# A change to a kernel

A Trainium2 kernel in raw Bass. Each change is traced through the code before it is run; then its result is given, and at the end why.

## The inputs

From the reference program:

~~~python
D_MODEL = 1024
BATCH = 1
SEQ = 512
DEPTH = 1
D_CONV = D_MODEL
CONV_WIDTH = 3
HEAD_DIM = 64
N_HEADS = D_MODEL // HEAD_DIM
N_KV_HEADS = N_HEADS // 8
GROUP = N_HEADS // N_KV_HEADS
WINDOW = 128
BLOCK = 128
N_BUCKETS = 32
MAX_DISTANCE = 128
D_FF = 4 * D_MODEL
EPS = 1e-6
NEG_INF = -1e30
Q_COLS = N_HEADS * HEAD_DIM
KV_COLS = N_KV_HEADS * HEAD_DIM
IN_COLS = 3 * D_CONV + Q_COLS + 2 * KV_COLS + 2 * D_MODEL
SPLITS = (D_CONV, 2 * D_CONV, 3 * D_CONV,
          3 * D_CONV + Q_COLS,
          3 * D_CONV + Q_COLS + KV_COLS,
          3 * D_CONV + Q_COLS + 2 * KV_COLS,
          3 * D_CONV + Q_COLS + 2 * KV_COLS + D_MODEL)
kernel_name = "hybrid_conv_swa_gated_block"
_drawn_inputs = setup_inputs
def setup_inputs(seed: int = 0) -> dict:
    key = jax.random.key(seed)
    ks = jax.random.split(key, 14)
    f32 = jnp.float32
    nrm = lambda k, shape, scale: jax.random.normal(k, shape, f32) * scale
    return {
        "x": nrm(ks[0], (BATCH, SEQ, D_MODEL), 1.0),
        "attn_norm_g": 1.0 + nrm(ks[1], (DEPTH, D_MODEL), 0.05),
        "w_in": nrm(ks[2], (DEPTH, D_MODEL, IN_COLS), D_MODEL ** -0.5),
        "conv_w": nrm(ks[3], (DEPTH, CONV_WIDTH, D_CONV), CONV_WIDTH ** -0.5),
        "w_conv_out": nrm(ks[4], (DEPTH, D_CONV, D_MODEL), D_CONV ** -0.5),
        "attn_sinks": nrm(ks[5], (DEPTH, N_HEADS), 0.5),
        "rel_bias": nrm(ks[6], (N_BUCKETS, N_HEADS), 0.5),
        "w_attn_out": nrm(ks[7], (DEPTH, Q_COLS, D_MODEL), Q_COLS ** -0.5),
        "w_o": nrm(ks[8], (DEPTH, D_MODEL, D_MODEL), D_MODEL ** -0.5),
        "mlp_norm_g": 1.0 + nrm(ks[9], (DEPTH, D_MODEL), 0.05),
        "w_up": nrm(ks[10], (DEPTH, D_MODEL, D_FF), D_MODEL ** -0.5),
        "w_down": nrm(ks[11], (DEPTH, D_FF, D_MODEL), D_FF ** -0.5),
        "final_norm_g": 1.0 + nrm(ks[12], (D_MODEL,), 0.05),
    }
def setup_inputs(seed=0):
    import zlib
    import numpy as np
    out = dict(_drawn_inputs(seed))
    spreads = {}
    factors = {'attn_sinks': 8.0}
    for name, (base, spread) in spreads.items():
        noise = np.random.default_rng([zlib.crc32(name.encode()), seed]).standard_normal(out[name].shape)
        drawn = base * np.exp(spread * noise) if base else spread * noise
        out[name] = __import__('jax').numpy.asarray(drawn.astype(out[name].dtype))
    for name, factor in factors.items():
        out[name] = (out[name] * factor).astype(out[name].dtype)
    return out
~~~

## The kernel

This version passes the check below. Parts that the changes do not touch are left out, as marked.

~~~python
from contextlib import ExitStack
import numpy as np
import concourse.bass as bass
from concourse import mybir
F32 = mybir.dt.float32
F32R = mybir.dt.float32r
ALU = mybir.AluOpType
ACT = mybir.ActivationFunctionType
P = 128
D = 1024
T = 512
KT = D // P
TB = T // P
HEADS, KV, HD = 16, 2, 64
QUADS = 4
WINDOW, BUCKETS, MAX_DIST = 128, 32, 128
FF = 4 * D
EPS, NEG = 1e-6, -1e30
SCALE = HD ** -0.5
COL_B, COL_C, COL_X, COL_Q = 0, D, 2 * D, 3 * D
COL_KV = 4 * D
COL_GC = COL_KV + 2 * KV * HD
COL_GA = COL_GC + D
SC = 256
S_KV = 0
S_MIX = 1
S_OUT = S_MIX + 3 * 4
STAGES = 13
GC, GA, CO, AO, WO = range(5)
M1, N2, M6, M5, M7, M3, N4 = range(7)
# ... lines 31 to 38 stand in the diff
    exact = BUCKETS // 2
    ratio = np.log(np.maximum(n, exact).astype(np.float32) / exact) / np.log(MAX_DIST / exact)
    large = np.minimum(exact + (ratio * (BUCKETS - exact)).astype(np.int32), BUCKETS - 1)
    return np.where(n < exact, n, large)
def weight_slot(s):
    if s == S_KV:
        return 0
    return (1, 0, 2)[(s - S_MIX) % 3]
def raw_slot(c):
    if c < 2 * S_MIX:
        return 2 + c
    return (c - 2 * S_MIX) % 3
def raw_uses(c):
    return sum(raw_slot(x) == raw_slot(c) for x in range(c + 1))
# ... lines 53 to 77 left out
    before = [m for m in range(n) if slots[m] == slots[n]]
# ... lines 79 to 104 left out
        self.reg, self.first, self.end = reg, first, end
# ... lines 106 to 114 left out
def index(it):
    return it if isinstance(it, int) else it.reg
def first_of(it):
    return it if isinstance(it, int) else it.first
def build(nc, x, attn_norm_g, w_in, conv_w, w_conv_out, attn_sinks, rel_bias, w_attn_out, w_o,
          mlp_norm_g, w_up, w_down, final_norm_g, out):
    ctx = ExitStack()
    with ctx:
# ... lines 123 to 144 left out
        xn = place("xn", [P, TB, D], offset=one_at)
        mixed = place("mixed", [P, KT, T], offset=one_at)
        hid = place("hid", [P, KT, T], offset=one_at)
        res = place("res", [P, TB, D], offset=one_at + 4 * KT * T)
# ... lines 149 to 170 left out
        gfin = place("gfin", [P, D], offset=ty_at)
# ... lines 172 to 195 left out
        q_raw = {i: place(f"q_raw{i}", [P, 2048], offset=o) for i, o in q_at.items() if i != N4}
        q_raw[N4] = q_raw[M6]
# ... lines 198 to 212 left out
        rms = place("rms", [P, 2, TB])
# ... lines 214 to 216 left out
        rms3 = place("rms3", [P, 3, TB])
# ... lines 218 to 226 left out
        pair = [ctx.enter_context(nc.psum_tensor(f"pair{i}", [P, 2, T], F32)) for i in range(4)]
        bank = [pair[i // 2][:, i % 2, :] for i in range(8)]
# ... lines 229 to 233 left out
        B_KV, B_TILE = 2, 2
        Q_REGION = {N2: 0, M5: 2, M3: 2}
        def sem(name):
            return ctx.enter_context(nc.semaphore(name))
# ... lines 238 to 244 left out
        free_act = [sem(f"free_act{j}") for j in range(2)]
        free_dve = [sem(f"free_dve{j}") for j in range(2)]
        ident_step, zeroed, ext_step = sem("ident_step"), sem("zeroed"), sem("ext_step")
        par_t, par_ready = sem("par_t"), sem("par_ready")
        sq_done, rms_step, xn_ready, xt_ready = sem("sq_done"), sem("rms_step"), sem("xn_ready"), sem("xt_ready")
        h_hi, h_ready = sem("h_hi"), sem("h_ready")
# ... lines 251 to 258 stand in the diff
        k_hi, vt_done, v_ready, conv1 = sem("k_hi"), sem("vt_done"), sem("v_ready"), sem("conv1")
        qs_hi, qs_ready, vs_hi, vs_ready = sem("qs_hi"), sem("qs_ready"), sem("vs_hi"), sem("vs_ready")
# ... lines 261 to 287 left out
        gained, gained_late = sem("gained"), sem("gained_late")
        out_early, out_late = [sem(f"out_early{b}") for b in range(TB)], sem("out_late")
# ... lines 290 to 298 left out
        def cols(start, size):
            return bass.ds(start, size)
# ... lines 301 to 361 left out
        def _(sp):
# ... lines 363 to 375 left out
            def q_weights(kh, nh, k0, n):
                return w_in.rearrange("(k p) n -> p k n", p=P)[:, cols(4 * kh + k0, n), cols(COL_Q + 512 * nh, 512)]
            def load_x(b):
                sp.dma_start(xn[:, b, :], x[b * P:(b + 1) * P, :]).then_inc(x_in[b], 16)
            def load_q_half(i, kh, e, done):
                sp.dma_start(q_raw[i][:, 1024 * e:1024 * e + 1024].rearrange("p (k n) -> p k n", k=2),
                             q_weights(kh, 0, 2 * e, 2)).then_inc(done, 16)
            def load_q(i, kh, nh, done):
                sp.dma_start(q_raw[i][:, :].rearrange("p (k n) -> p k n", k=4), q_weights(kh, nh, 0, 4)).then_inc(done, 16)
# ... lines 385 to 390 left out
            load_q_half(N2, 1, 0, q_b21[0])
            load_q_half(N2, 1, 1, q_b21[1])
# ... lines 393 to 404 stand in the diff
            sp.wait_ge(q_prod, 8)
            band = bass.AP(bias_rows, 0, [[1, P], [3 * P, HEADS], [1, 2 * P]])
            sp.dma_start(bias[:, :, :], band).then_inc(bias_in, 16)
            sp.wait_ge(q_prod, 12)
            for n in range(4):
                if n:
                    load_t(S_MIX, 3, n, w_in, n * SC + COL_C)
                load_t(S_MIX + 1, 3, n, w_in, n * SC + COL_X)
                load_t(S_MIX + 2, 3, n, w_in, n * SC + COL_B)
# ... lines 414 to 417 left out
            def load_sum(k):
                for part, t in enumerate(gate_part(HS[k])):
# ... lines 420 to 433 left out
            wait_strip(sp, S_MIX + 9)
            load_block(GC, 0, 0)
            wait_strip(sp, S_MIX + 10)
# ... lines 437 to 470 left out
            sp.dma_start(gfin[:, :], bass.AP(final_norm_g.tensor, 0, [[0, P], [1, D]])).then_inc(gfin_in, 16)
            def store(eng, b, ch):
                eng.dma_start(out[rows_of(b), 512 * ch:512 * ch + 512],
                              res[:, b, 512 * ch:512 * ch + 512]).then_inc(out_done, 16)
            for b, late in ((0, 1), (0, 0), (1, 1), (1, 0), (2, 1), (2, 0), (3, 1)):
# ... lines 476 to 478 left out
                else:
                    sp.wait_ge(out_early[b], 1)
# ... lines 481 to 483 left out
        def _(pool):
# ... lines 485 to 494 left out
            def add_q(i, kh, nh, done):
                pool.dma_start(q_raw[i][:, :].rearrange("p (k n) -> p k n", k=4),
                               w_in.rearrange("(k p) n -> p k n", p=P)[:, cols(4 * kh, 4), cols(COL_Q + 512 * nh, 512)],
                               accum_op=ALU.add).then_inc(done, 16)
            g.memset(ext[:, :], NEG).then_inc(ext_step, 1)
            pool.wait_ge(q_t3_base, 16)
            add_q(M7, 1, 1, q_t3_in)
# ... lines 502 to 504 left out
            for b in range(BUCKETS):
                dist = np.flatnonzero(bucket == b)
                m0, n = 2 * P - 1 - int(dist[-1]), len(dist)
# ... lines 508 to 515 stand in the diff
                for part, t in enumerate((hs_hi[k], hs_lo[k])):
                    pool.dma_start(h_sums[k, part, :, :], f32(t[:, :, :]).rearrange("p k n -> p (k n)")
                                   ).then_inc(hs_out, 16)
            store_sum(M6)
            pool.wait_ge(q_low, 5)
            add_q(N4, 1, 0, q_t4_in)
# ... lines 522 to 524 left out
            def mask(n, qd):
                for part, done in enumerate((pt_hi, pt_ready)):
# ... lines 527 to 529 left out
            def add_t3(s):
                pool.wait_ge(b12_in, 16 * s) if s else pool.wait_ge(t3_base, 16)
                if s == GA:
                    pool.wait_ge(hs_in[HS.index(M7)], 32)
                pool.dma_start(home_rows(home_of(s, "T3")), weights(s, 1, 1), accum_op=ALU.add).then_inc(t3_in, 16)
# ... lines 535 to 538 left out
            def t1_second(s):
                pool.wait_ge(t1_base, 16 * (s + 1))
                pool.dma_start(home_rows(home_of(s, "T1")), weights(s, 0, 1), accum_op=ALU.add).then_inc(t1_in, 16)
# ... lines 542 to 547 left out
            wait_strip(pool, S_MIX + 10)
# ... lines 549 to 560 left out
            def gain(b):
                pool.wait_ge(ss3_ready, b + 1)
                ch = early(b)
                r = res[:, b, 512 * ch:512 * ch + 512]
                g.tensor_tensor(r, r, gfin[:, 512 * ch:512 * ch + 512], ALU.mult).then_inc(gained, 1)
# ... lines 566 to 570 left out
        def _(pe):
            mm = nc.tensor.matmul
            def transposed_strip(s, step, it, t, tstep, rhs, hooks={}):
                first = first_of(it)
                w = wgt[weight_slot(s + step * first)][:, :, :].rearrange("p c (k n) -> p c k n", k=KT)
                quarters = [(j, e) for j in range(2) for e in range(2)]
                for q, (j, e) in enumerate(quarters):
# ... lines 578 to 583 left out
                    for k in range(4 * e, 4 * e + 4):
                        half = cols(j * P, P)
# ... lines 586 to 608 left out
            def transpose_probs(n, qd):
                wait(pe, p_ready, 4 * n + (qd + 1))
                wait(pe, pt_ready, 4 * n + qd)
                for i in range(4):
                    c = 2 * (i % 2) + i // 2
                    last = nc.tensor.transpose(bank[B_PT][:, c * P:(c + 1) * P], pr[:, qd % 2, i, P:2 * P], ident[:, :])
                last.then_inc(t_ready, 1)
            def values(n, qd):
# ... lines 617 to 622 left out
                for e, (kb, part) in enumerate(steps):
                    if e == 2:
                        wait(pe, pt_masked, 8 * n + (2 * qd - 6))
                    last = mm(bank[B_PV][:, :], vs[:, kb, kg, :, :].rearrange("p a d -> p (a d)"), pt[:, part, kb, :],
# ... lines 627 to 637 stand in the diff
                        last.then_inc(xt_ready, 1)
            def idle_transposes(n):
                for _ in range(n):
                    nc.tensor.transpose(bank[KT - 2][:, 3 * P:T], ident[:, :], ident[:, :])
            pe.wait_ge(ident_step, 3)
            idle_transposes(25)
            pe.wait_ge(rows_in, 16 * 3)
# ... lines 645 to 651 stand in the diff
                if i in HS:
                    ahi, alo = hs_hi[HS.index(i)][:, :, :], hs_lo[HS.index(i)][:, :, :]
# ... lines 654 to 656 left out
                for kind in range(3):
# ... lines 658 to 677 left out
                    for k, f in order:
                        if i in (M6, M5) and kind == 0 and (k, f) == (2, 0):
                            pe.wait_ge(q_high, {M6: 8, M5: 10}[i])
                        if early_ and k + 1 > seen:
                            seen = k + 1
                            if kind == 0:
                                pe.wait_ge(h_hi, 4 * at_ + k + 1)
                                pe.wait_ge(q_high, k + 1 if i == M1 else 4 + k // 2 + 1)
                            elif kind == 1:
                                pe.wait_ge(h_ready, 4 * at_ + k + 1)
                            elif k % 2 == 0:
                                pe.wait_ge(q_low, 2 * at_ + k // 2 + 1)
# ... lines 690 to 696 left out
            def late_transposes():
                pe.wait_ge(h_ready, 8)
                x_transposes(2)
                x_transposes(3)
            def kv_strip():
                w = wgt[weight_slot(S_KV)][:, :, :].rearrange("p c (k n) -> p c k n", k=KT)
# ... lines 703 to 715 stand in the diff
                        last = mm(acc, wl, h[:, 0, k, :], start=False, stop=end)
                    last.then_inc(half_ready[j], 1)
# ... lines 718 to 721 left out
            def value_transposes():
                pe.wait_ge(free_act[0], 1)
                pe.wait_ge(free_dve[1], 1)
                for b in range(TB):
                    last = nc.tensor.transpose(bank[B_VT][:, b * P:(b + 1) * P], ty[:, 1, b * P:(b + 1) * P],
                                               ident[:, :])
                last.then_inc(vt_done, 1)
            q_product(M6)
# ... lines 730 to 736 stand in the diff
            q_product(N4)
            pe.wait_ge(q_c11, 1)
            def mixer_block(n, it, before):
                def on(f, m, qd):
# ... lines 741 to 746 stand in the diff
                    0: ([on(values, before, 3)] if prev else []) + [on(scores, n, 1)],
                    2: [on(transpose_probs, n, 0)],
                    3: [on(scores, n, 2)]})
                transposed_strip(S_MIX + 2, 3, it, S_MIX + 2, 3, h, hooks={
# ... lines 751 to 758 left out
            def residual_transposes(i, j, r):
                for k in range(4):
                    for b in range(2):
                        last = nc.tensor.transpose(four(r)[:, k, b * P:(b + 1) * P],
                                                   res[:, 2 * i + b, 512 * j + k * P:512 * j + (k + 1) * P], ident[:, :])
# ... lines 764 to 809 left out
            def product(s, i, fresh, between={}):
# ... lines 811 to 820 left out
                for at_, (b, kind) in enumerate(order):
                    if n == 0 and kind == 0:
                        pe.wait_ge(free_dve[b], frees("D", b, S_OUT - 1))
# ... lines 824 to 827 left out
                    if b == 0:
                        if kind == 0:
# ... lines 830 to 834 left out
                            elif i in HS:
                                pe.wait_ge(hs_in[HS.index(i)], 32)
# ... lines 837 to 945 left out
        def _(act):
# ... lines 947 to 961 left out
            act.dma_start(prow[0:KT, :], attn_norm_g.rearrange("a (k p) -> (a k) p", p=P)).then_inc(rows_in, 16)
            act.dma_start(prow[KT:2 * KT, :], mlp_norm_g.rearrange("a (k p) -> (a k) p", p=P)).then_inc(rows_in, 16)
            act.dma_start(prow[2 * KT:5 * KT, :], conv_w.rearrange("a t (k p) -> (a t k) p", p=P)).then_inc(rows_in, 16)
            act.wait_ge(ident_step, 2)
            a(rms[:, 0, 0:1], eps[:, :], ACT.Sqrt)
            def root(b):
                act.wait_ge(x_in[b], 16)
                n = SQUARED[b]
                a(ta[:, :, :].rearrange("p a n -> p (a n)")[:, 0:n], xn[:, b, 0:n], ACT.Square,
                  accum_out=ssq[:, b:b + 1]).then_inc(sq_done, 1)
                act.wait_ge(sq_done, b + 1)
                if n < D:
                    act.wait_ge(share_done, b + 1)
                a(rms[:, 0, b:b + 1], ssq[:, b:b + 1], ACT.Sqrt, bias=share[:, b:b + 1] if n < D else eps[:, :],
                  scale=1.0 / D).then_inc(root_done, 1)
            def q_high_half(i, e):
                act.wait_ge((q_b11 if i == M1 else q_b21)[e], 16)
                n = 512 if i == M1 else 1024
# ... lines 980 to 986 stand in the diff
            def q_high_t2():
                act.wait_ge(q_prod, 2)
                for e in range(2):
                    c = cols(1024 * e, 1024)
                    act.wait_ge(q_t2, e + 1)
                    a(q_hi[0][:, c], q_raw[M6][:, c], ACT.Copy).then_inc(q_high, 1)
            def q_high_part(i):
                at_ = Q_ORDER.index(i)
                act.wait_ge({M7: q_t3_in, M3: q_b22, N4: q_t4_in}[i], 16)
# ... lines 996 to 1013 stand in the diff
            q_high_half(M1, 1)
# ... lines 1015 to 1035 stand in the diff
                a(hs_hi[k][:, :, :], hs_sum[k][:, :, :], ACT.Copy).then_inc(hs_split, 1)
            def q_copy(i, j, of, done, scale=1.0):
                act.wait_ge(q_prod, 2 * Q_ORDER.index(of) + 2)
# ... lines 1039 to 1044 left out
            a(ty[:, 1, :], bank[B_KV][:, :], ACT.Copy).then_inc(free_act[0], 1)
# ... lines 1046 to 1050 left out
            q_copy(0, 1, M6, q_c12_base, -1.0)
# ... lines 1052 to 1064 left out
            act.wait_ge(q_c12, 1)
            act.wait_ge(q_c22, 1)
            def stage_queries(n):
                wait(act, qk_ready, 4 * n)
                act.wait_ge(free_dve[1], frees("D", 1, S_MIX - 1))
                act.wait_ge(free_act[0], frees("A", 0, S_MIX - 1))
                for par in range(2):
                    half = slice(HD * par, HD * par + HD)
                    a(qs[half, :, par, ::-1], qa[half, :, cols(n * P, P)], ACT.Copy).then_inc(qs_hi, 1)
# ... lines 1074 to 1086 left out
            def probs_hi(n, qd):
                wait(act, pv_ready, 4 * n + qd)
                wait(act, t_ready, 4 * n + (qd + 1))
                a(pt[:, 0, 1, :], bank[B_PT][:, :], ACT.Copy).then_inc(pt_hi, 1)
            def lo_share(n, qd):
                wait(act, pv_ready, 4 * n + (qd + 1))
                a(pv_low[:, :], bank[B_PV][HD:2 * HD, :], ACT.Copy).then_inc(low_out, 1)
            def high_part(s, i):
                n, name = unit(s, i), MOVING[i]
                if name in ("T2", "T4"):
                    act.wait_ge(t_sum, 2 * s + ("T2", "T4").index(name) + 1)
# ... lines 1098 to 1100 left out
                if n == 0:
                    wait_strip(act, S_MIX + 9)
# ... lines 1103 to 1107 left out
            def mixer_block(n, it, before):
# ... lines 1109 to 1114 left out
                for j in range(2):
                    act.wait_ge(half_ready[j], at(lambda v: v + 1, S_MIX, 3, it))
                    a(ta[:, j, :], bank[j][:, :], ACT.Copy).then_inc(free_act[j], 1)
# ... lines 1118 to 1164 left out
            def s_high(s, i):
                at_ = part_no(s, i)
                if i in (M1, N2, N4):
                    if s == CO:
                        for j in range(2):
                            act.wait_ge(free_dve[j], frees("D", j, S_OUT - 1))
# ... lines 1171 to 1179 left out
                src, first = four(0) if (s, i) == (WO, N2) else part_source(s, i), 0
                if (s, i) == (WO, N2):
                    first = 2
                    a(s_hi_tile[slot_of(s, i)][:, 0:2, :], src[:, 0:2, :], ACT.Copy).then_inc(o_first, 1)
                a(s_hi_tile[slot_of(s, i)][:, first:4, :], src[:, first:4, :], ACT.Copy).then_inc(s_hi, 1)
# ... lines 1185 to 1193 left out
            def copy_out(s, dst, i, scale=1.0):
                act.wait_ge(prod, 14 * s + 2 * i + 2)
                if s == GC:
                    act.wait_ge(conv1, 6 * TB)
                    for j in range(2):
                        act.wait_ge(free_dve[j], frees("D", j, S_OUT - 1))
# ... lines 1200 to 1338 left out
            for s in range(WO + 1, STAGES, 2):
                first = s == WO + 1
# ... lines 1341 to 1354 left out
                if first:
                    act.wait_ge(rr2_step, 1)
                    a(rr2[:, 0, :], ss2[:, 2, :], ACT.Sqrt, bias=eps[:, :], scale=1.0 / D).then_inc(rr2_step, 1)
# ... lines 1358 to 1363 left out
                if first:
                    act.wait_ge(rrow_t, 1)
                    a(rrow[:, :], bank[7], ACT.Copy).then_inc(rrow_ready, 1)
# ... lines 1367 to 1398 left out
            a(rms3[:, 0, :], ss3[:, 0, :], ACT.Identity, bias=eps[:, :], scale=1.0 / D).then_inc(root3_part, 1)
            act.wait_ge(root3_part, 1)
            def root_of(b):
# ... lines 1402 to 1408 left out
                a(rms3[:, 1, b:b + 1], ss3[:, 1, b:b + 1], ACT.Sqrt, bias=rms3[:, 0, b:b + 1],
                  scale=1.0 / D).then_inc(root3_done, 1)
            def scale_early(b):
# ... lines 1412 to 1418 stand in the diff
                  scale=rms3[:, 2, b:b + 1]).then_inc(out_early[b], 1)
            root_of(0)
# ... lines 1421 to 1426 left out
            act.wait_ge(out_early[3], 1)
            act.dma_start(out[rows_of(3), 512:D], res[:, 3, 512:D]).then_inc(out_done, 16)
        @block.vector
        def _(dve):
            v = nc.vector
            def lo_chunks(s, step=0, it=0, chunks=(0, 1)):
                s1 = s + step * first_of(it)
                for e in chunks:
                    wait(dve, hi_ready, at(lambda w: 2 * w + e + 1, s, step, it))
                    w = wgt[weight_slot(s1)]
                    v.tensor_tensor(w[:, 1, 1024 * e:1024 * e + 1024], raw[raw_slot(2 * s1 + e)][:, :],
                                    f32(w[:, 0, 1024 * e:1024 * e + 1024]), ALU.subtract).then_inc(lo_ready, 1)
            def share_of_squares(b):
                n = D - SQUARED[b]
                dve.wait_ge(x_in[b], 16)
                v.tensor_tensor_reduce(out=ty[:, b, 0:n], in0=xn[:, b, D - n:D], in1=xn[:, b, D - n:D], scale=1.0 / D,
                                       scalar=EPS, op0=ALU.mult, op1=ALU.add, accum_out=share[:, b:b + 1]
                                       ).then_inc(share_done, 1)
            def scale_x(b):
# ... lines 1446 to 1452 stand in the diff
                v.tensor_tensor(q_lo[i][:, c], q_raw[i][:, c], f32(q_hi[at_ % 2][:, c]), ALU.subtract).then_inc(q_low, 1)
            def q_low_part(i):
                at_ = Q_ORDER.index(i)
                dve.wait_ge(q_high, {M6: 8, M5: 10}.get(i, at_ + 7))
                if i == M6:
# ... lines 1458 to 1481 stand in the diff
            scale_x(1)
            dve.wait_ge(par_t, 1)
            v.tensor_copy(pcol[:, :], bank[KT - 1][:, T - 5 * KT:T]).then_inc(par_ready, 1)
            dve.wait_ge(par_ready, 1)
# ... lines 1486 to 1497 stand in the diff
            late_low(0)
            lo_chunks(S_KV, chunks=(0,))
            late_low(1)
            lo_chunks(S_KV, chunks=(1,))
            late_low(2)
            late_low(3)
            def h_part(part, i, j):
                return f32(four_of(h[:, part, :, :], i, j))
# ... lines 1506 to 1512 stand in the diff
            def h_s2():
                step_done(2)
                dve.wait_ge(wide, 8)
                v.scalar_tensor_tensor(out=hs_sum[1][:, :, :], in0=four_of(qa, 1, 1), scalar=-1.0, in1=hs_sum[0][:, :, :],
                                       op0=ALU.mult, op1=ALU.subtract).then_inc(hs_step, 1)
            def h_s1():
                v.tensor_tensor(hs_sum[2][:, :, :], four_of(qa, 1, 0), four_of(qa, 1, 1), ALU.subtract).then_inc(hs_step, 1)
            def h_s4():
                step_done(3)
                v.tensor_tensor(hs_sum[3][:, :, :], h_part(0, 0, 1), hs_sum[1][:, :, :], ALU.add).then_inc(hs_step, 1)
                step_done(5)
                v.tensor_tensor(hs_sum[3][:, :, :], hs_sum[3][:, :, :], h_part(1, 0, 1), ALU.add).then_inc(hs_step, 1)
            def sum_low(i):
                dve.wait_ge(hs_split, H_HIGHS[i] + 1)
                k = HS.index(i)
                v.tensor_tensor(hs_lo[k][:, :, :], hs_sum[k][:, :, :], f32(hs_hi[k][:, :, :]), ALU.subtract
                                ).then_inc(hs_ready, 1)
            def q_sum_t2():
                dve.wait_ge(q_t3_in, 16)
# ... lines 1532 to 1537 stand in the diff
                c = four_of(qa, i, j)
                v.tensor_tensor(c, c, four(Q_REGION.get(of, 3)), op).then_inc(done, 1)
            h_s3()
            h_s2()
            q_sum_t2()
# ... lines 1543 to 1554 stand in the diff
                for up in range(2):
                    i = v.scalar_tensor_tensor(out=klo[HD * up:HD * up + HD, kg, :], in0=bank[B_KV + 1][src, :],
# ... lines 1557 to 1570 stand in the diff
                    wait(dve, qs_hi, 2 * n + (par + 1))
                    v.tensor_tensor(qs[other, :, par, ::-1], qa[half, :, cols(n * P, P)], f32(qs[half, :, par, ::-1]),
                                    ALU.subtract).then_inc(qs_ready, 1)
            def stage_values(n):
                wait(dve, vs_hi, n + 1)
                for kb in keys_of(n)[0]:
                    i = v.tensor_tensor(vs[:, kb, :, 1, :], block_values(n, kb), f32(vs[:, kb, :, 0, :]), ALU.subtract)
                i.then_inc(vs_ready, 1)
            def add_bias(n, qd):
                wait_apart(dve, qk_ready, 4 * n + (qd + 1))
                _, lo = keys_of(n)
                for i in range(4):
                    head = 4 * qd + i
                    i_ = v.tensor_tensor_reduce(
                        out=pr[:, qd % 2, i, lo:2 * P],
                        in0=bank[B_SC + i // 2][:, 256 * (i % 2) + lo:256 * (i % 2) + 256],
# ... lines 1587 to 1596 left out
            def normalise(n, qd):
                s = qd % 2
                wait(dve, exp_ready, 4 * n + (qd + 1))
                v.tensor_tensor(tot[:, s, :], den[:, s, :], snk_d[:, s, :], ALU.add).then_inc(tot_ready, 1)
# ... lines 1601 to 1607 left out
            def probs_lo(n, qd):
                wait(dve, pt_hi, 4 * n + (qd + 1))
                v.tensor_tensor(pt[:, 1, 1, :], bank[B_PT][:, :], f32(pt[:, 0, 1, :]), ALU.subtract).then_inc(pt_ready, 1)
# ... lines 1611 to 1617 left out
            def conv(n, it, j):
                dve.wait_ge(half_ready[j], at(lambda w: w + 1, S_MIX + 1, 3, it))
                dve.wait_ge(free_act[j], at(lambda w: frees("A", j, w), S_MIX, 3, it))
                v.tensor_tensor(tz[:, j, 2:T + 2], bank[j][:, :], ta[:, j, :], ALU.mult).then_inc(free_dve[j], 1)
                dve.wait_ge(free_dve[j], at(lambda w: frees("D", j, w), S_MIX + 1, 3, it))
                def tap(i):
                    return pcol[:, cols(n * 2 + (j + (2 + i) * KT), 1)]
                v.tensor_scalar(ty[:, j, :], tz[:, j, 2:T + 2], tap(2), None, ALU.mult).then_inc(conv1, 1)
                for i in (1, 0):
                    dve.wait_ge(conv1, n * 6 + (3 * j + 2 - i))
                    v.scalar_tensor_tensor(out=ty[:, j, :], in0=tz[:, j, i:T + i], scalar=tap(i), in1=ty[:, j, :],
                                           op0=ALU.mult, op1=ALU.add).then_inc(conv1, 1)
            def conv_gate(n, it, j):
                dve.wait_ge(half_ready[j], at(lambda w: w + 1, S_MIX + 2, 3, it))
                wait(dve, conv1, n * 6 + (3 * j + 3))
                v.tensor_tensor(y[:, cols(n * 2 + j, 1), :], bank[j][:, :].rearrange("p (a n) -> p a n", a=1),
                                ty[:, j:j + 1, :], ALU.mult).then_inc(free_dve[j], 1)
            def sum_t2(s):
# ... lines 1636 to 1642 left out
                v.tensor_tensor(t2, b11, t3, ALU.add).then_inc(t_sum, 1)
            def sum_t4(s):
# ... lines 1645 to 1657 left out
                v.tensor_tensor(t4, b21, t2, ALU.add).then_inc(t_sum, 1)
            def low_part(s, i):
                n, home = unit(s, i), home_of(s, MOVING[i])
                dve.wait_ge(m_hi, n + 1)
                v.tensor_tensor(home_lo[home][:, :], home_raw[home][:, :], f32(high[n % 2][:, :]),
                                ALU.subtract).then_inc(m_lo, 1)
            def mixer_block(n, it, before):
                first = before is None
# ... lines 1666 to 1702 left out
            v.tensor_tensor(vdif[:, :, :], vnat[:, 0:TB - 1, :], vnat[:, 1:TB, :], ALU.subtract).then_inc(v_ready, 1)
# ... lines 1704 to 1709 left out
            def s_low(s, i):
# ... lines 1711 to 1713 left out
                v.tensor_tensor(s_lo_tile[slot][:, :, :], src[:, :, :], f32(s_hi_tile[slot][:, :, :]),
                                ALU.subtract).then_inc(s_lo, 1)
            def s3(s):
                if s == CO:
                    for j in range(2):
                        dve.wait_ge(free_dve[j], frees("D", j, S_OUT - 1))
# ... lines 1720 to 1725 left out
                v.tensor_tensor(a_part(s, 1, 0), a_part(s, 0, 0), a_part(s, 1, 0), ALU.subtract).then_inc(sums(s), 1)
            def s2(s):
# ... lines 1728 to 1732 left out
                v.scalar_tensor_tensor(out=sum_of(s, 2)[:, :, :], in0=a_part(s, 1, 1), scalar=-1.0, in1=a_part(s, 1, 0),
                                       op0=ALU.mult, op1=ALU.subtract).then_inc(sums(s), 1)
            def s1(s):
# ... lines 1736 to 1738 left out
                v.tensor_tensor(sum_of(s, 1)[:, :, :], a_part(s, 0, 0), sum_of(s, 2)[:, :, :], ALU.add).then_inc(sums(s), 1)
            def s4(s):
# ... lines 1741 to 1744 left out
                v.tensor_tensor(a_part(s, 0, 1), a_part(s, 0, 1), sum_of(s, 2)[:, :, :], ALU.add).then_inc(sums(s), 1)
# ... lines 1746 to 1749 left out
            def drain_n4(s, b):
# ... lines 1751 to 1754 left out
                v.tensor_tensor(r, r, pair[region(s, N4)][:, b, :], ALU.add).then_inc(drained, 1)
            def add_residual():
# ... lines 1757 to 1759 left out
                v.tensor_tensor(acc, acc, res[:, 3, 0:512], ALU.add).then_inc(rested, 1)
            def drain_last_m3(b):
# ... lines 1762 to 1765 left out
                v.tensor_tensor(r, r, pair[region(s, M3)][:, b, :], ALU.add).then_inc(drained, 1)
            def h2_low(i):
                src = {M1: h2_a11, N2: h2_a12, N4: h2_a22}.get(i, h2_sum[i])
                dve.wait_ge(h2_split, i + 1)
                v.tensor_tensor(h2_lo[i][:, :, :], src[:, :, :], f32(h2_hi[i][:, :, :]), ALU.subtract).then_inc(h2_ready, 1)
            def h2_s3_s2():
                dve.wait_ge(h2_raw, 16)
                v.tensor_tensor(h2_sum[M7][:, :, :], h2_a11[:, :, :], h2_a21[:, :, :], ALU.subtract).then_inc(h2_sums, 1)
                dve.wait_ge(h2_sums, 1)
                v.scalar_tensor_tensor(out=h2_sum[M6][:, :, :], in0=h2_a22[:, :, :], scalar=-1.0, in1=h2_sum[M7][:, :, :],
                                       op0=ALU.mult, op1=ALU.subtract).then_inc(h2_sums, 1)
            def h2_s1_s4():
                dve.wait_ge(h2_sums, 2)
                v.tensor_tensor(h2_sum[M5][:, :, :], h2_a11[:, :, :], h2_sum[M6][:, :, :], ALU.add).then_inc(h2_sums, 1)
                v.tensor_tensor(h2_sum[M3][:, :, :], h2_a12[:, :, :], h2_sum[M6][:, :, :], ALU.add).then_inc(h2_sums, 1)
            def token_sums():
                dve.wait_ge(ss2_ready, 2 * TB)
                v.tensor_tensor(ss2[:, 2, :], ss2[:, 0, :], ss2[:, 1, :], ALU.add).then_inc(rr2_step, 1)
# ... lines 1784 to 1789 left out
            def sum_c11(s):
                dve.wait_ge(copied, 3 * up_no(s) + 1)
                dve.wait_ge(prod, 14 * s + 2 * N2 + 2)
                v.tensor_tensor(zc11[:, :, :], zc11[:, :, :], four(region(s, N2)),
                                ALU.add).then_inc(summed, 1)
            def sum_c22(s):
                dve.wait_ge(copied, 3 * up_no(s) + 3)
                dve.wait_ge(prod, 14 * s + 2 * M7 + 2)
                v.tensor_tensor(zc22[:, :, :], zc22[:, :, :], four(region(s, M7)),
                                ALU.subtract).then_inc(summed, 1)
# ... lines 1800 to 1815 left out
            def gate_attn(at_):
# ... lines 1817 to 1819 left out
                v.tensor_tensor(u, u, src[:, :, :], ALU.mult).then_inc(weighed, 1)
            def merge(at_):
# ... lines 1822 to 1824 left out
                v.tensor_tensor(u, u, attn_gate(at_), ALU.add).then_inc(mix_done, 1)
            def relu(s, at_):
# ... lines 1827 to 1833 left out
                v.scalar_tensor_tensor(out=z[:, :, :], in0=src[:, :, :], scalar=0.0, in1=factors, op0=ALU.max,
                                       op1=ALU.mult).then_inc(relu_done, 1)
# ... lines 1836 to 1929 left out
            drain(WO, 0, 0, 0, N2, ALU.add)
# ... lines 1931 to 1934 left out
            drain(WO, 1, 0, 1, M6, ALU.subtract)
            low_part(WO, M7)
            dve.wait_ge(res_in[1], 16)
            drain(WO, 2, 1, 1, M5, ALU.add)
# ... lines 1939 to 1941 left out
            drain(WO, 3, 1, 1, M7, ALU.subtract)
            low_part(WO, N4)
            s_low(WO, N4)
            drain(WO, 4, 0, 1, M3, ALU.add)
# ... lines 1946 to 1970 left out
            def factor(b):
                dve.wait_ge(root3_done, b + 1)
                v.reciprocal(rms3[:, 2, b:b + 1], rms3[:, 1, b:b + 1]).then_inc(fin_step, 1)
            def gain(b):
                dve.wait_ge(ss3_ready, b + 1)
                ch = early(b)
                r = res[:, b, 512 * ch:512 * ch + 512]
                v.tensor_tensor(r, r, gfin[:, 512 * ch:512 * ch + 512], ALU.mult).then_inc(gained_late, 1)
            def scale_late(b):
# ... lines 1980 to 1983 left out
                v.scalar_tensor_tensor(out=r, in0=src, scalar=rms3[:, 2, b:b + 1], in1=gfin[:, 512 * ch:512 * ch + 512],
                                       op0=ALU.mult, op1=ALU.mult).then_inc(out_late, 1)
            for s in range(WO + 1, STAGES, 2):
                last = s + 2 > STAGES - 1
                if s > WO + 1:
                    drain(s - 1, 5, 1, 0, N4, ALU.add)
# ... lines 1990 to 2013 left out
                drain(s + 1, 0, 0, 0, M1, ALU.add)
# ... lines 2015 to 2017 left out
                if last:
                    drain(s + 1, 1, 0, 0, N2, ALU.add)
# ... lines 2020 to 2023 left out
                drain(s + 1, 1 + more, 0, 1, M6, ALU.subtract)
                s_low(s + 1, M7)
                low_part(s + 1, M7)
                drain(s + 1, 2 + more, 1, 1, M5, ALU.add)
                s_low(s + 1, M3)
                low_part(s + 1, M3)
                drain(s + 1, 3 + more, 1, 1, M7, ALU.subtract)
# ... lines 2031 to 2037 left out
                else:
                    sum_t2(s + 2)
                    drain(s + 1, 4 + more, 0, 1, M3, ALU.add)
                    low_part(s + 2, M1)
                    sum_t4(s + 2)
            factor(0)
# ... lines 2044 to 2057 stand in the diff
          "mlp_norm_g", "w_up", "w_down", "final_norm_g"]
def kernel(**inputs):
# ... lines 2060 to 2069 left out
    result = nc.dram_tensor("out_0", (1, T, D), F32, kind="ExternalOutput").ap()
# ... lines 2071 to 2073 left out
~~~

## The check

Each version is built for the chip and then run in the instruction-level simulator with its race detector on. The run must end, and the outputs must be finite and agree with the reference within bounds. A version can fail by a data race, a semaphore race, a deadlock, NaN or inf, wrong values, a read of memory that it has not written, or a refusal by the build. The simulator fills memory that was never written with NaN and refuses most reads of bytes that still belong to an earlier tile.

## Change 1, to the kernel above

~~~diff
--- before.py
+++ after.py
@@ -31,8 +31,7 @@
 MOVING = ("B11", "B21", "T2", "T1", "T3", "B22", "T4")
 H_SUMS = {M6: 0, M5: 1, M7: 2, M3: 3}
 H_HIGHS = {M7: 0, M6: 1, M5: 2, M3: 3}
-LATE_TILES = (0, 4, 1, 5, 2, 6, 3, 7)
-KV_ORDER = (0, 1, 4, 5, 2, 6, 3, 7)
+XN_PARTS = (1, 2, 1, 2)
 SQUARED = (D // 2, 3 * D // 4, D, D)
 def t5_bucket(dist):
     n = np.maximum(dist, 0)
@@ -251,8 +250,8 @@
         wide, share_done = sem("wide"), sem("share_done")
         q_b11, q_b21 = ([sem(f"{n}{e}") for e in range(2)] for n in ("q_b11_", "q_b21_"))
         q_b22 = sem("q_b22")
-        q_t1_base, q_t1_in, q_t3_base, q_t3_in, q_t4_in, q_t2 = (
-            sem(n) for n in ("q_t1_base", "q_t1_in", "q_t3_base", "q_t3_in", "q_t4_in", "q_t2"))
+        q_t1_base, q_t1, q_t3_base, q_t3_in, q_t4_in, q_t2 = (
+            sem(n) for n in ("q_t1_base", "q_t1", "q_t3_base", "q_t3_in", "q_t4_in", "q_t2"))
         q_high, q_low, q_prod = sem("q_high"), sem("q_low"), sem("q_prod")
         q_c11, q_c12, q_c22, q_c21 = (sem(n) for n in ("q_c11", "q_c12", "q_c22", "q_c21"))
         q_c11_base, q_c12_base, q_c22_base = (sem(n) for n in ("q_c11_base", "q_c12_base", "q_c22_base"))
@@ -393,12 +392,12 @@
             load_q(M7, 0, 1, q_t3_base)
             load_t(S_KV, 0, 0, w_in, COL_KV)
             sp.wait_ge(xt_ready, 8)
-            load_q(M5, 0, 0, q_t1_base)
+            load_q(M5, 0, 1, q_t1_base)
             sp.wait_ge(ext_step, 1 + BUCKETS)
             sp.dma_start(bias_rows[:, :], ext[:, :]).then_inc(bias_out, 16)
             sp.wait_ge(bias_out, 16)
             sp.wait_ge(lo_ready, 2)
-            sp.wait_ge(q_t1_in, 16)
+            sp.wait_ge(q_t1_base, 16)
             load_q(M3, 1, 1, q_b22)
             sp.wait_ge(q_prod, 6)
             load_t(S_MIX, 3, 0, w_in, COL_C)
@@ -508,8 +507,6 @@
                 g.tensor_copy(ext[:, m0:m0 + n], rbt[:, b:b + 1].to_broadcast([HEADS, n])).then_inc(ext_step, 1)
             for t in (tz[:, :, 0:2],):
                 g.memset(t, 0.0).then_inc(zeroed, 1)
-            pool.wait_ge(q_t1_base, 16)
-            add_q(M5, 0, 1, q_t1_in)
             def store_sum(i):
                 pool.wait_ge(hs_ready, H_SUMS[i] + 1)
                 k = HS.index(i)
@@ -627,11 +624,12 @@
                               start=(e == 0), stop=(e == len(steps) - 1))
                 last.then_inc(pv_ready, 1)
             def tile_place(k):
-                return bank[B_TILE + k % 4][:, 2 * P * (k // 4):2 * P * (k // 4) + 2 * P]
+                return bank[B_TILE + k // 2][:, 2 * P * (k % 2):2 * P * (k % 2) + 2 * P]
             def x_transposes(b):
-                pe.wait_ge(xn_ready, b + 1)
                 for n in range(4):
-                    for k in (n, n + 4):
+                    if n % (4 // XN_PARTS[b]) == 0:
+                        pe.wait_ge(xn_ready, sum(XN_PARTS[:b]) + n // (4 // XN_PARTS[b]) + 1)
+                    for k in (2 * n, 2 * n + 1):
                         last = nc.tensor.transpose(tile_place(k)[:, P * (b % 2):P * (b % 2) + P],
                                                    xn[:, b, k * P:(k + 1) * P], ident[:, :])
                     if b % 2:
@@ -645,7 +643,7 @@
             nc.tensor.transpose(bank[KT - 1][:, T - 5 * KT:T], prow[:, :], ident[0:5 * KT, 0:5 * KT]).then_inc(par_t, 1)
             x_transposes(0)
             x_transposes(1)
-            idle_transposes(4)
+            idle_transposes(2)
             def q_product(i, between={}):
                 at_ = Q_ORDER.index(i)
                 whi, wlo = (t[:, :].rearrange("p (k n) -> p k n", k=4) for t in (q_hi[at_ % 2], q_lo[i]))
@@ -703,13 +701,13 @@
                 for j in range(2):
                     if j:
                         pe.wait_ge(wide, 4)
-                    for at_, k in enumerate(KV_ORDER):
+                    for k in range(KT):
                         if j == 0:
                             pe.wait_ge(lo_ready, k // 4 + 1)
-                            pe.wait_ge(h_ready, 8 + max(LATE_TILES.index(k), 1) + 1)
+                            pe.wait_ge(h_ready, 8 + max(k, 1) + 1)
                         half = cols((1 - j) * P, P)
                         wh, wl = w[:, 0, k, half], w[:, 1, k, half]
-                        first, end = at_ == 0, at_ == KT - 1
+                        first, end = k == 0, k == KT - 1
                         acc = bank[B_KV + j][:, :]
                         mm(acc, wh, h[:, 0, k, :], start=first, stop=False)
                         mm(acc, wh, h[:, 1, k, :], start=False, stop=False)
@@ -730,7 +728,6 @@
             q_product(M5)
             pe.wait_ge(q_c12_base, 1)
             q_product(M7)
-            value_transposes()
             pe.wait_ge(q_c22_base, 1)
             q_product(M3)
             pe.wait_ge(q_c22, 1)
@@ -741,6 +738,7 @@
                     return lambda: f(m, qd)
                 prev = before is not None
                 transposed_strip(S_MIX, 3, it, S_MIX, 3, h, hooks={
+                    0: [] if prev else [value_transposes],
                     1: [on(values, before, 2)] if prev else [],
                     2: [on(scores, n, 0)] + ([on(transpose_probs, before, 3)] if prev else [])})
                 transposed_strip(S_MIX + 1, 3, it, S_MIX + 1, 3, h, hooks={
@@ -980,7 +978,7 @@
                 for c0 in range(1024 * e, 1024 * e + 1024, n):
                     a(q_hi[Q_ORDER.index(i) % 2][:, cols(c0, n)], q_raw[i][:, cols(c0, n)], ACT.Copy).then_inc(q_high, 1)
             def q_high_t1(e):
-                act.wait_ge(q_t1_in, 16)
+                act.wait_ge(q_t1, e + 1)
                 act.wait_ge(q_prod, 2 * Q_ORDER.index(N2) + 2)
                 c = cols(1024 * e, 1024)
                 a(q_hi[1][:, c], q_raw[M5][:, c], ACT.Copy).then_inc(q_high, 1)
@@ -996,18 +994,18 @@
                 act.wait_ge(q_prod, 2 * (at_ - 2) + 2)
                 a(q_hi[at_ % 2][:, :], q_raw[i][:, :], ACT.Copy).then_inc(q_high, 1)
             def tile_of(k):
-                return bank[B_TILE + k % 4][:, 2 * P * (k // 4):2 * P * (k // 4) + 2 * P]
-            def tile_high(half, at_, k):
-                act.wait_ge(xt_ready, 4 * half + k % 4 + 1)
+                return bank[B_TILE + k // 2][:, 2 * P * (k % 2):2 * P * (k % 2) + 2 * P]
+            def tile_high(half, k):
+                act.wait_ge(xt_ready, 4 * half + k // 2 + 1)
                 a(h[:, 0, k, cols(2 * P * half, 2 * P)], tile_of(k), ACT.Copy, scale=pcol[:, g1 + k:g1 + k + 1]
                   ).then_inc(h_hi, 1)
-            def tile_whole(at_, k):
-                if at_ > 1:
-                    act.wait_ge(h_ready, 8 + 2 * (at_ // 2) + 2)
+            def tile_whole(k):
+                if k > 1:
+                    act.wait_ge(h_ready, 8 + 2 * (k // 2) + 2)
                 a(qa[:, k, cols(2 * P, 2 * P)], tile_of(k), ACT.Copy, scale=pcol[:, g1 + k:g1 + k + 1]).then_inc(wide, 1)
             def late_high(n):
-                for at_ in (2 * n, 2 * n + 1):
-                    tile_high(1, at_, LATE_TILES[at_])
+                for k in (2 * n, 2 * n + 1):
+                    tile_high(1, k)
             root(0)
             root(1)
             q_high_half(M1, 0)
@@ -1015,21 +1013,20 @@
             root(2)
             act.wait_ge(par_ready, 1)
             for k in range(4, 8):
-                act.wait_ge(h_ready, k - 3)
-                tile_high(0, k, k)
+                tile_high(0, k)
             q_high_half(N2, 0)
             q_high_half(N2, 1)
             root(3)
             late_high(0)
-            tile_whole(0, 0)
-            tile_whole(1, 4)
+            tile_whole(0)
+            tile_whole(1)
             hi_chunks(S_KV, chunks=(0,))
             late_high(1)
             hi_chunks(S_KV, chunks=(1,))
             late_high(2)
             late_high(3)
-            for k in (1, 5, 2, 3, 6, 7):
-                tile_whole(LATE_TILES.index(k), k)
+            for k in range(2, KT):
+                tile_whole(k)
             def sum_high(i):
                 act.wait_ge(hs_step, {M7: 2, M6: 3, M5: 4, M3: 6}[i])
                 k = HS.index(i)
@@ -1412,7 +1409,7 @@
                 if b < 2:
                     act.wait_ge(gained, b + 1)
                 else:
-                    act.wait_ge(gained_late, b - 1)
+                    act.wait_ge(gained_late, 1)
                 act.wait_ge(fin_step, b + 1)
                 ch = early(b)
                 a(res[:, b, 512 * ch:512 * ch + 512], res[:, b, 512 * ch:512 * ch + 512], ACT.Copy,
@@ -1446,7 +1443,10 @@
                 dve.wait_ge(root_done, b + 1)
                 v.reciprocal(rms[:, 1, b:b + 1], rms[:, 0, b:b + 1]).then_inc(rms_step, 1)
                 dve.wait_ge(rms_step, b + 1)
-                v.tensor_scalar(xn[:, b, :], xn[:, b, :], rms[:, 1, b:b + 1], None, ALU.mult).then_inc(xn_ready, 1)
+                n = D // XN_PARTS[b]
+                for c0 in range(0, D, n):
+                    v.tensor_scalar(xn[:, b, c0:c0 + n], xn[:, b, c0:c0 + n], rms[:, 1, b:b + 1], None, ALU.mult
+                                    ).then_inc(xn_ready, 1)
             def q_low_half(i, e):
                 at_, c = Q_ORDER.index(i), cols(1024 * e, 1024)
                 dve.wait_ge(q_high, 2 * e + 2 if i == M1 else 4 + e + 1)
@@ -1458,24 +1458,21 @@
                     dve.wait_ge(q_prod, 2)
                 v.tensor_tensor(q_lo[i][:, :], q_raw[i][:, :], f32(q_hi[at_ % 2][:, :]), ALU.subtract).then_inc(q_low, 1)
             def tile_of(k):
-                return bank[B_TILE + k % 4][:, 2 * P * (k // 4):2 * P * (k // 4) + 2 * P]
+                return bank[B_TILE + k // 2][:, 2 * P * (k % 2):2 * P * (k % 2) + 2 * P]
             def tile_high(k):
-                dve.wait_ge(xt_ready, k + 1)
+                dve.wait_ge(xt_ready, k // 2 + 1)
                 v.tensor_scalar(h[:, 0, k, 0:2 * P], tile_of(k), pcol[:, g1 + k:g1 + k + 1], None, ALU.mult
                                 ).then_inc(h_hi, 1)
-            def tile_low(half, at_, k):
-                if half:
-                    dve.wait_ge(h_hi, 8 + 2 * (at_ // 2) + 2)
-                    if at_ < 2:
-                        dve.wait_ge(wide, 2)
-                else:
-                    dve.wait_ge(h_hi, at_ + 1)
+            def tile_low(half, k):
+                dve.wait_ge(h_hi, 8 * half + 2 * (k // 2) + 2)
+                if half and k < 2:
+                    dve.wait_ge(wide, 2)
                 t = cols(2 * P * half, 2 * P)
                 v.scalar_tensor_tensor(out=h[:, 1, k, t], in0=tile_of(k), scalar=pcol[:, g1 + k:g1 + k + 1],
                                        in1=f32(h[:, 0, k, t]), op0=ALU.mult, op1=ALU.subtract).then_inc(h_ready, 1)
             def late_low(n):
-                for at_ in (2 * n, 2 * n + 1):
-                    tile_low(1, at_, LATE_TILES[at_])
+                for k in (2 * n, 2 * n + 1):
+                    tile_low(1, k)
             share_of_squares(0)
             share_of_squares(1)
             scale_x(0)
@@ -1486,12 +1483,12 @@
             for k in range(4):
                 tile_high(k)
             for k in range(4):
-                tile_low(0, k, k)
+                tile_low(0, k)
             q_low_half(M1, 0)
             q_low_half(M1, 1)
             scale_x(2)
             for k in range(4, 8):
-                tile_low(0, k, k)
+                tile_low(0, k)
             scale_x(3)
             q_low_half(N2, 0)
             q_low_half(N2, 1)
@@ -1506,7 +1503,7 @@
             def step_done(n):
                 dve.wait_ge(hs_step, n)
             def h_s3():
-                dve.wait_ge(wide, 6)
+                dve.wait_ge(wide, 4)
                 v.tensor_tensor(hs_part[:, :, :], h_part(0, 0, 0), four_of(qa, 1, 0), ALU.subtract).then_inc(hs_step, 1)
                 step_done(1)
                 v.tensor_tensor(hs_sum[0][:, :, :], hs_part[:, :, :], h_part(1, 0, 0), ALU.add).then_inc(hs_step, 1)
@@ -1532,6 +1529,11 @@
                 for e in range(2):
                     c = cols(1024 * e, 1024)
                     v.tensor_tensor(q_raw[M6][:, c], q_raw[M1][:, c], q_raw[M7][:, c], ALU.add).then_inc(q_t2, 1)
+            def q_sum_t1():
+                dve.wait_ge(q_t1_base, 16)
+                for e in range(2):
+                    c = cols(1024 * e, 1024)
+                    v.tensor_tensor(q_raw[M5][:, c], q_raw[M5][:, c], q_raw[M1][:, c], ALU.add).then_inc(q_t1, 1)
             def q_add(i, j, of, base, done, op):
                 dve.wait_ge(base, 1)
                 dve.wait_ge(q_prod, 2 * Q_ORDER.index(of) + 2)
@@ -1543,12 +1545,17 @@
             sum_low(M6)
             h_s1()
             q_low_part(M6)
+            q_sum_t1()
             sum_low(M5)
+            q_low_part(M5)
             q_add(0, 0, N2, q_c11_base, q_c11, ALU.add)
-            q_low_part(M5)
             sum_low(M7)
             q_low_part(M7)
             h_s4()
+            sum_low(M3)
+            q_low_part(M3)
+            q_add(1, 1, M7, q_c22_base, q_c22, ALU.subtract)
+            q_low_part(N4)
             for kg in range(KV):
                 src = slice(HD * kg, HD * kg + HD)
                 dve.wait_ge(k_hi, 2 * kg + 2)
@@ -1557,14 +1564,10 @@
                                                scalar=SCALE, in1=f32(khi[src, kg, :]), op0=ALU.mult,
                                                op1=ALU.subtract)
             i.then_inc(free_dve[1], 1)
-            sum_low(M3)
-            q_low_part(M3)
-            q_add(1, 1, M7, q_c22_base, q_c22, ALU.subtract)
+            lo_chunks(S_MIX)
+            q_add(0, 1, M3, q_c12_base, q_c12, ALU.add)
             dve.wait_ge(vt_done, 1)
             v.tensor_copy(vnat[:, :, :], bank[B_VT][:, :].rearrange("p (b n) -> p b n", b=TB)).then_inc(v_ready, 1)
-            q_low_part(N4)
-            q_add(0, 1, M3, q_c12_base, q_c12, ALU.add)
-            lo_chunks(S_MIX)
             def stage_queries(n):
                 for par in range(2):
                     half, other = slice(HD * par, HD * par + HD), slice(HD - HD * par, 2 * HD - HD * par)
@@ -2044,14 +2047,14 @@
             dve.wait_ge(gfin_in, 16)
             scale_late(0)
             drain_n4(STAGES - 1, 0)
-            gain(2)
             factor(1)
+            gain(3)
             scale_late(1)
-            gain(3)
             factor(2)
             scale_late(2)
-            dve.wait_ge(gained_late, 1)
-            v.tensor_scalar(res[:, 2, 512:D], res[:, 2, 512:D], rms3[:, 2, 2:3], None, ALU.mult).then_inc(out_early[2], 1)
+            r = res[:, 2, 512:D]
+            v.scalar_tensor_tensor(out=r, in0=r, scalar=rms3[:, 2, 2:3], in1=gfin[:, 512:D], op0=ALU.mult,
+                                   op1=ALU.mult).then_inc(out_early[2], 1)
             factor(3)
             scale_late(3)
 INPUTS = ["x", "attn_norm_g", "w_in", "conv_w", "w_conv_out", "attn_sinks", "rel_bias", "w_attn_out", "w_o",
~~~

### Trace

1. Hunks in order.
 - Constants: `LATE_TILES` and `KV_ORDER` go; `XN_PARTS = (1, 2, 1, 2)` arrives.
 - Semaphores: `q_t1_in` becomes `q_t1`.
 - SP: M5's raw load takes column half 1; the wait before `load_q(M3...)` is on `q_t1_base`.
 - Pool: the accumulating `add_q(M5, ...)` and its wait go.
 - PE: `tile_place` maps tile k to bank 2 + k // 2, half k % 2; `x_transposes` walks k = 2n, 2n+1 with finer `xn_ready` waits; `idle_transposes(2)`; the KV strip runs k in order; `value_transposes` moves into a mixer hook.
 - ACT: `q_high_t1` waits `q_t1`; `tile_of`, `tile_high`, `tile_whole` are renumbered; `act.wait_ge(h_ready, k - 3)` goes; `scale_early` waits `gained_late` 1.
 - DVE: `scale_x` in parts; `tile_high`/`tile_low` waits in pairs; `h_s3` waits `wide` 4; `q_sum_t1` is new; klo, `lo_chunks(S_MIX)` and the vnat copy are reordered; the tail is changed.

2. `xn_ready`. The increments per block are 1, 2, 1, 2, so the totals after each block are 1, 3, 4, 6. PE waits: b=0, n=0 gives 0+0+1 = 1. For b=1, n=0 gives 1+0+1 = 2 and n=2 gives 3. For b=2 the wait is 4; for b=3 they are 5 and 6. At n=0,1 the tiles are k=0..3, which is columns 0:512, the first part of two. The counts match the data read, and all increments come from DVE in order.

3. PSUM tiles. Tiles 0,1 sit in bank 2, 2,3 in bank 3, 4,5 in bank 4, 6,7 in bank 5. In the first half DVE's `tile_high` reads banks 2 and 3 and ACT's reads banks 4 and 5, so those two loops share no bank. `xt_ready` is 1..4 in the first half; tile k needs k // 2 + 1, which both sides use. The removed ACT wait had kept ACT's tile k off the bank of DVE's tile k-4; the new layout makes that purpose unnecessary. Did that wait carry any other ordering? It ordered increments too, which leads to step 4.

4. `h_hi` in the first half. Two engines increment it: DVE's `tile_high(k)` for k=0..3 and ACT's `tile_high(0, k)` for k=4..7. In the version before, ACT's k=4 waited `h_ready` 1, so it followed DVE's `tile_low(0, 0, 0)`, itself queued after all four DVE `tile_high`s. The first four `h_hi` counts were then DVE's.
 After the change, ACT runs `root(2)`, `act.wait_ge(par_ready, 1)`, then `tile_high(0, 4)` with `act.wait_ge(xt_ready, 3)`. DVE increments `par_ready`, waits on it itself, then runs `tile_high(0)` with `dve.wait_ge(xt_ready, 1)`. PE raises `xt_ready` from 1 to 4 in `x_transposes(1)` with no wait on `h_hi` or `h_ready`. Nothing printed orders ACT's increment after any of DVE's four.

5. Which waits does that hurt? `tile_low(0, 0)` on DVE waits `h_hi` 8*0 + 0 + 2 = 2. The count 2 can be DVE 0 and DVE 1, or DVE 0 and ACT 4, or ACT 4 and ACT 5. It then reads `f32(h[:, 0, 0, t])`, which DVE tile 0 wrote. Does DVE's own queue close it? The Trainium skill's VectorE page says the drain does not make a same-engine read after write safe without a semaphore, so queue order is not enough.
 For k=2 the wait is 4, which ACT 4, ACT 5 plus two of DVE's meet equally.

6. PE depends on the same counts across engines. `pe.wait_ge(h_hi, 4 * at_ + k + 1)` for M1 (at_ = 0) waits 1, 2, 3, 4 for k=0..3, meant as `h[:, 0, 0..3]`. With ACT 4 first, the wait for 1 passes while DVE tile 0 may be unwritten. The wait for 4 passes with two DVE and two ACT increments, leaving tiles 2 and 3 unfinished. No queue order between DVE and PE helps here. So the wait is one that different increments can meet, with a possible data race behind it.
 Does PE's other wait, `q_high` k + 1, order it? Those are ACT increments from `q_high_half(M1, ...)`, issued before `root(2)`, so they say nothing of DVE's `tile_high`s. The suspicion stands.

7. Second half. Only ACT increments `h_hi` from 9 to 16. `late_transposes` waits `h_ready` 8, which follows every first-half `tile_low`; the last of these waits `h_hi` 8, all eight increments. PE then rewrites banks 2..5 with no reader left. `tile_low(1, 0)` waits 10 and `wide` 2, so ACT has finished reading bank 2; `tile_whole(2)` waits `h_ready` 8+2+2 = 12, so DVE has left bank 3. These alternate cleanly.

8. KV strip. Its j=0 accumulator is bank 2; the wait `h_ready` 10 covers `tile_low(1, 0)` and `(1, 1)`, which needed `wide` 2. Its j=1 accumulator is bank 3, and `wide` 4 means tiles 2 and 3 were copied. `h_s3` with `wide` 4 reads `four_of(qa, 1, 0)`; its definition is left out, but if that is k=0..3 the new in-order copies cover it.

9. T1. M5 now loads columns 512 on, rows `kh` 0 (B12), and `q_sum_t1` subtracts nothing: it adds `q_raw[M1]` (B11), the same sum the accumulate made. `q_t1` rises 1, 2 and `q_high_t1(e)` waits e + 1. `q_low_part(M5)` waits `q_high` 10 = 4+2+2+2. "Subtracts nothing" only means the operation is `ALU.add`. The order of `q_low` keeps M6 as the fifth, so Pool's `q_low` 5 still covers M6 before N4's alias is refilled.

10. `value_transposes` needs `free_act[0]` 1 and `free_dve[1]` 1. DVE raises the latter at klo, ahead of `dve.wait_ge(vt_done, 1)`, and `lo_chunks(S_MIX)` and the `q_c12` add also precede that wait, so no cycle shows. The hook's exact position inside `transposed_strip` is left out.

11. Tail. Only `gain(3)` raises `gained_late`, to 1, before `scale_early(3)` waits 1. Block 2's early half is scaled and multiplied by `gfin[:, 512:D]` in one DVE instruction, ordered by `factor(2)`; `fin_step` is waited for in lines partly left out. The product is the same.

12. Forecast. Steps 2, 3 and 7 to 11 show no fault. Steps 4 to 6 show `h_hi` counting two unordered engines against thresholds that name particular tiles, on every schedule from the first loop after `par_ready`. The mixed count is met first and is a semaphore race; the stale reads of `h` behind it are the consequence. The version is expected to fail as a semaphore race.

Verdict before the run: it fails with a semaphore race (chance of passing: 14 in 100).

### Result

The version failed with a semaphore race.

~~~text
SemaphoreRace: Activation (I-5295) increments semaphore 132:h_hi from 4 to 5 and is not ordered after PE (I-656)'s wait for it >= 1, which can be met by DVE (I-6361) (incremented it to 1) and also by this update: on hardware the wait may pass after either.
~~~

## Trying a fix

Steps 4 and 6: PE's M1 wait for h_hi >= 1 means DVE's first tile, but Activation's k=4 update is unordered with it once `act.wait_ge(h_ready, k - 3)` is gone. One ACT wait for h_hi 4 puts its first-half updates after DVE's four.

~~~diff
--- before.py
+++ after.py
@@ -1013,4 +1013,5 @@
             root(2)
             act.wait_ge(par_ready, 1)
+            act.wait_ge(h_hi, 4)
             for k in range(4, 8):
                 tile_high(0, k)
~~~

Only DVE can now supply the first four counts, so ACT's are ordered after the increments that PE's waits 1 to 4 and DVE's waits 2 and 4 counted. DVE's four tiles need nothing from the ACT loop, so no cycle appears. Counts stay unchanged. The main risk is a fault hidden so far: `q_sum_t1` rereads `q_raw[M1]`, whose placement and possible reuse are left out, and the moved value transposes rest on left-out lines. Chance of passing: 76 in 100.

The patched version passed the check.

The run confirms that one wait closes the race and that no fault behind it shows in the check; the patched version was not run on a chip. The patch cures the fault but adds more order than the data need: ACT's tiles 4 to 7 use other banks, yet wait for DVE's four, giving up that overlap. By the code, one `act.wait_ge(h_ready, 1)` there would also order the increments, at a later point; that version was not run. The `q_raw[M1]` risk rested on left-out placements.

## Why change 1 failed

An increment that a `>=` wait did not count is safe when it is ordered after the wait, or after the increments that the wait counted. ACT's tile 4 had neither order. Before the change, it followed `tile_low(0, 0, 0)`, which DVE's in-order queue puts after all four `tile_high`s.

A chip could give wrong values: if ACT came first, PE could read `h[:, 0, 0]` before DVE wrote it. That follows from the code; that order was not run.

The trace in hindsight. Steps 4 and 6 decided it, and step 6 named the very wait that failed. As to a chip, step 5 overreaches. It says "so queue order is not enough", but three DVE instructions lie between `tile_high(k)` and `tile_low(0, k)` for each k, and the VectorE page measured that one intervening DVE op removes the stale read. On a chip the harm therefore rests on PE's waits. The recounts of `xn_ready` (1, 3, 4, 6) and of `q_high` (4+2+2+2 = 10) hold. Steps 8, 10 and 11 leaned on left-out lines (`four_of`, the hook's place, some `fin_step` waits); the patched version keeps those lines and passed, so the check found no fault there.

To carry over. When a change removes a wait, check whether that wait also kept two engines' increments of one shared semaphore in sequence, and list every updater that could meet each threshold on it.
